# A change to a kernel

A Trainium2 kernel in raw Bass. Each change is traced through the code before it is run; then its result is given, and at the end why.

## The inputs

From the reference program:

~~~python
D_MODEL = 1024
BATCH = 1
SEQ = 512
DEPTH = 1
DEC_BATCH = 1
DEC_SEQ = 1024
PAST_LEN = 128
MIX_WIDTH = D_MODEL
FNET_WIDTH = MIX_WIDTH // 2
FNET_GROUPS = 4
FNET_GROUP_DIM = FNET_WIDTH // FNET_GROUPS
HGRN_WIDTH = MIX_WIDTH - FNET_WIDTH
HGRN_HEADS = 4
HGRN_DK = 128
HGRN_DV = HGRN_WIDTH // HGRN_HEADS
QK_WIDTH = HGRN_HEADS * HGRN_DK
V_WIDTH = HGRN_HEADS * HGRN_DV
IN_WIDTH = FNET_WIDTH + 3 * QK_WIDTH + 2 * V_WIDTH
CHUNK = 64
N_EXPERTS = 16
EC_CAPACITY_FACTOR = 2
D_FF_EXPERT = 2 * D_MODEL
RMS_EPS = 1e-6
kernel_name = "fnet_hgrn2_expert_choice_hybrid_encoder"
_drawn_inputs = setup_inputs
def setup_inputs(seed: int = 0) -> dict:
    key = jax.random.key(seed)
    ks = jax.random.split(key, 15)
    f32 = jnp.float32
    def dense(k, shape, fan_in):
        return jax.random.normal(k, shape, f32) * fan_in ** -0.5
    def gain(k, shape):
        return 1.0 + 0.02 * jax.random.normal(k, shape, f32)
    return {
        "x_prompt": jax.random.normal(ks[0], (BATCH, SEQ, D_MODEL), f32),
        "x_sample": jax.random.normal(ks[1], (DEC_BATCH, DEC_SEQ, D_MODEL), f32),
        "norm_mix": gain(ks[2], (DEPTH, D_MODEL)),
        "w_in": dense(ks[3], (DEPTH, D_MODEL, IN_WIDTH), D_MODEL),
        "w_fnet": dense(ks[4], (DEPTH, FNET_GROUPS, FNET_GROUP_DIM, FNET_GROUP_DIM), FNET_GROUP_DIM),
        "lb_fwd": 1.0 + 0.1 * jax.random.normal(ks[5], (DEPTH, QK_WIDTH), f32),
        "lb_bwd": 1.0 + 0.1 * jax.random.normal(ks[6], (DEPTH, QK_WIDTH), f32),
        "hgrn_out_norm": gain(ks[7], (DEPTH, HGRN_DV)),
        "w_out": dense(ks[8], (DEPTH, MIX_WIDTH, D_MODEL), MIX_WIDTH),
        "norm_ffn": gain(ks[9], (DEPTH, D_MODEL)),
        "w_router": dense(ks[10], (DEPTH, D_MODEL, N_EXPERTS), D_MODEL),
        "w_gate": dense(ks[11], (DEPTH, N_EXPERTS, D_MODEL, D_FF_EXPERT), D_MODEL),
        "w_up": dense(ks[12], (DEPTH, N_EXPERTS, D_MODEL, D_FF_EXPERT), D_MODEL),
        "w_down": dense(ks[13], (DEPTH, N_EXPERTS, D_FF_EXPERT, D_MODEL), D_FF_EXPERT),
        "norm_final": gain(ks[14], (D_MODEL,)),
    }
def setup_inputs(seed=0):
    import zlib
    import numpy as np
    out = dict(_drawn_inputs(seed))
    spreads = {}
    factors = {'norm_mix': 3.246, 'hgrn_out_norm': 5.335, 'norm_ffn': 3.715, 'norm_final': 2.872}
    for name, (base, spread) in spreads.items():
        noise = np.random.default_rng([zlib.crc32(name.encode()), seed]).standard_normal(out[name].shape)
        drawn = base * np.exp(spread * noise) if base else spread * noise
        out[name] = __import__('jax').numpy.asarray(drawn.astype(out[name].dtype))
    for name, factor in factors.items():
        out[name] = (out[name] * factor).astype(out[name].dtype)
    return out
~~~

## The kernel

This version passes the check below. Parts that the changes do not touch are left out, as marked.

~~~python
from contextlib import ExitStack
import concourse.bass as bass
from concourse import mybir
import itertools
import numpy as np
F32 = mybir.dt.float32
F32R = mybir.dt.float32r
U32 = mybir.dt.uint32
U8 = mybir.dt.uint8
ALU = mybir.AluOpType
ACT = mybir.ActivationFunctionType
AX_X = mybir.AxisListType.X
P = 128
D = 1024
KT = D // P
BLK = 512
SEQS = ((0, 512), (512, 1024))
NT = 1536
NB = NT // BLK
TT = NT // P
# ... lines 21 to 29 left out
NE = 16
FF = 2048
CAP_S, CAP_P = 128, 64
CAP = CAP_S + CAP_P
ROWS, PROMPT_ROW = 48, 32
S_SLOTS, P_SLOTS = CAP_S // 8, CAP_P // 8
# ... lines 36 to 42 stand in the diff
STRIPS = [slice(i, i + STRIP) for i in range(0, P, STRIP)]
def list_of(t):
    return next(i for i, (first, tiles, _) in enumerate(LISTS) if first <= t < first + tiles)
def list_rows(i):
    return slice(LISTS[i][2], LISTS[i][2] + NE)
# ... lines 48 to 53 left out
class HeadWeights:
    def __init__(self, nc, sb, sem, w_heads):
        self.nc, self.w_heads = nc, w_heads
# ... lines 57 to 60 left out
        self.hi_done, self.lo_done = sem("w_hi_done"), sem("w_lo_done")
# ... lines 62 to 69 left out
    def high(self, act, m):
        act.wait_ge(self.loaded[m % 2], 16 * (m // 2 + 1))
        self.nc.scalar.copy(self.half(self.hi, m), self.raw[:, m % 2]).then_inc(self.hi_done, 1)
# ... lines 73 to 80 left out
        self.nc, self.u_dram, self.w_fnet, self.channel_dft = nc, u_dram, w_fnet, channel_dft
# ... lines 82 to 90 left out
        self.const_loaded, self.m_filled, self.m_ready = sem("const_loaded_c"), sem("m_filled"), sem("m_ready")
# ... lines 92 to 109 left out
        for first, n in SEQS:
# ... lines 111 to 123 left out
        self.nc, self.x_dram, self.norm_mix, self.identity, self.weights = nc, x_dram, norm_mix, identity, weights
# ... lines 125 to 129 left out
        self.ident = sb("ident_a", [P, P])
# ... lines 131 to 133 left out
        self.eps = sb("eps_a", [P, 1])
        self.x_loaded = [sem(f"x_loaded{i}") for i in range(self.R)]
        self.const_loaded, self.set_up = sem("const_loaded_a"), sem("set_up_a")
        self.squared, self.rooted, self.inverted = sem("x_squared"), sem("x_rooted"), sem("x_inverted")
        self.h_ready, self.transposed = sem("h_ready"), sem("h_transposed")
        self.hi_done, self.lo_done = sem("h_hi_done"), sem("h_lo_done")
# ... lines 140 to 211 left out
def heads_phase(nc, x_dram, norm_mix, weights, lb_params, out_norm, identity, masks, hT_hi, hT_lo, y_dram, u_dram, fourier, y_stored):
    with ExitStack() as ctx:
        sb = lambda n, s, dt=F32: ctx.enter_context(nc.sbuf_tensor(n, s, dt))
# ... lines 215 to 237 left out
        ident = sb("ident_b", [P, P])
# ... lines 239 to 245 left out
        eps = sb("eps_b", [P, 1])
# ... lines 247 to 250 left out
        norm.banks = o_acc + [bank[SC[1]]]
# ... lines 252 to 341 left out
        const_loaded, const_set = sem("const_loaded_b"), sem("const_set_b")
# ... lines 343 to 380 left out
        with nc.Block(no_gpsimd_drain=True) as block:
# ... lines 382 to 548 left out
            def _(dve):
# ... lines 550 to 572 left out
                for ev in timeline:
# ... lines 574 to 641 left out
                    elif kind == "update":
# ... lines 643 to 650 left out
                        else:
                            dve.wait_ge(state_ready[d], done)
                            ins = nc.vector.scalar_tensor_tensor(
# ... lines 654 to 679 left out
            def _(pe):
# ... lines 681 to 700 left out
                for ev in timeline:
# ... lines 702 to 711 left out
                    if kind in ("begin", "proj"):
# ... lines 713 to 716 left out
                        cols = slice(b * BLK, (b + 1) * BLK)
# ... lines 718 to 812 left out
                pe.wait_ge(fourier.const_loaded, 32)
                for f in range(2):
# ... lines 815 to 819 left out
                    last.then_inc(fourier.m_filled, 1)
class ExpertStart:
    RAW = RING = 3
    EARLY = 2
    OTHER_LOADS = 2
    def __init__(self, nc, sb, sem, weights, big_hi, big_lo, early_raw, loaded, rows_loaded):
        self.nc, self.weights, self.big_hi, self.big_lo, self.early_raw = nc, weights, big_hi, big_lo, early_raw
# ... lines 827 to 833 stand in the diff
        raw_width = self.RAW * KT * BLK
        self.raw = wide[:, 0:raw_width].rearrange("p (r k n) -> p r k n", r=self.RAW, k=KT)
        self.xs = wide[0:CAP_S, raw_width:raw_width + D]
        self.rest = wide[:, raw_width + D:]
# ... lines 838 to 840 left out
        self.hi_done, self.lo_done = sem("ew_hi_done"), sem("ew_lo_done")
        self.chosen, self.back, self.tokens_ready = sem("chosen"), sem("turned_back"), sem("tokens_ready")
        self.first_rows_asked, self.gathered = sem("first_rows_asked"), sem("x_gathered")
    def place(self, big, c):
        first = (c + 1) % self.RING * BLK
# ... lines 846 to 857 left out
    def low_early(self, eng, on, c, tiles):
        eng.wait_ge(self.hi_done, c + 1)
        return on.tensor_tensor(self.lo(c)[:, tiles], self.place(self.early_raw, c)[:, tiles],
                                            self.hi(c)[:, tiles].bitcast(F32), ALU.subtract)
# ... lines 862 to 869 left out
def merge_lists(then, nc, best, where, first, count, merged, spare):
# ... lines 871 to 873 left out
    then(nc.vector.tensor_scalar(later_at, where[list_rows(first + 1), count - 1::-1], float(LISTS[first][1] * P), None, ALU.add))
    then(nc.vector.tensor_copy(at, where[rows, 0:count]))
    then(nc.vector.tensor_tensor(is_first, best[rows, 0:count], later_top, ALU.is_ge))
    then(nc.vector.copy_predicated(later_at, is_first, at))
    copies = merged[0].shape[1] // count
    shape = [NE, copies, count]
    top, token = (x.rearrange("e (n c) -> e n c", n=copies) for x in merged)
# ... lines 881 to 887 stand in the diff
    with ExitStack() as ctx:
        sb = lambda n, s, dt=F32: ctx.enter_context(nc.sbuf_tensor(n, s, dt))
# ... lines 890 to 892 left out
        wo_hi, wo_lo, ident = ahead.wo_hi, ahead.wo_lo, ahead.ident
        chosen_rows = ahead.chosen_token[0:NE]
        uT, even, m, folded, FOLD = fourier.u, fourier.even, fourier.m, fourier.folded, fourier.FOLD
        RT, HR = 4, 4
# ... lines 897 to 907 left out
        spare = [sb(f"merge_spare{i}", [NE, CAP_S]) for i in range(3)] + [sb("merge_mask", [NE, CAP_S], U8)]
        merged = ahead.chosen_gate[0:NE], chosen_rows
# ... lines 910 to 917 stand in the diff
        eps = sb("eps_d", [P, 1])
        banks = [pb(f"bank_d{i}", [P, BLK]) for i in range(8)]
        ob = banks[0:4]
        tb = [bank[:].rearrange("p (k t) -> p k t", k=4) for bank in banks[4:6]]
        lg = banks[6][:, 0:NE]
        rt = banks[7][0:LIST_ROWS].rearrange("p (k t) -> p k t", k=CH)
        SS, RMS, RSTD, NMAX, SUM, RSUM = range(6)
        head_pieces = [(GROUPS + h, b) for b in (1, 2, 0) for h in range(HEADS)]
# ... lines 926 to 932 stand in the diff
        def head_raw(n):
# ... lines 934 to 946 left out
        const_loaded, set_up = sem("const_loaded_d"), sem("set_up_d")
        x_loaded = [sem(f"x_loaded_d{i}") for i in range(2)]
        filled, added = sem("out_filled"), sem("x2_ready")
        x2_stored, h_stored = stored
        squared, rooted, inverted, h_ready = sem("x2_squared"), sem("x2_rooted"), sem("x2_inverted"), sem("h2_ready")
# ... lines 952 to 955 left out
        HALF = BLK // 2
        folded_tiles = []
        for first, n in SEQS:
# ... lines 959 to 966 left out
        with nc.Block(no_gpsimd_drain=True) as block:
# ... lines 968 to 995 left out
            def _(pool):
                def load_table(n):
                    if n >= RT:
                        pool.wait_ge(tab_used, n - RT + 1)
                    pool.dma_start(tab[:, n % RT], tables[n]).then_inc(tab_loaded[n % RT], 16)
# ... lines 1001 to 1008 left out
                nc.gpsimd.memset(eps[:], EPS).then_inc(set_up, 1)
# ... lines 1010 to 1012 left out
                pool.dma_start(wr[:], w_router.rearrange("(k p) e -> p k e", p=P)).then_inc(const_loaded, 16)
                pool.dma_start(nf_col[:], norm_ffn_cols).then_inc(const_loaded, 16)
# ... lines 1015 to 1021 stand in the diff
                    if t < TT:
                        row = ORDER[t] * P
                        if t >= 2:
                            pool.wait_ge(x2_stored[t % 2], 16 * (t // 2))
                            pool.wait_ge(h_ready, t - 1)
                            pool.wait_ge(squared, t - 1)
                            pool.wait_ge(transposed, 2 * (t - 1))
                        pool.dma_start(x[:, t % 2], x_dram[row:row + P]).then_inc(x_loaded[t % 2], 16)
                    if t >= 1:
                        s = t - 1
                        row = s * P
                        pool.wait_ge(added, 2 * s + 2)
                        pool.dma_start(acc[row:row + P], x[:, s % 2]).then_inc(x2_stored[s % 2], 16)
                        if t == TT:
                            pool.wait_ge(h_stored, 16 * (TT - 1))
# ... lines 1037 to 1043 left out
            def _(act):
# ... lines 1045 to 1066 left out
                for g in range(GROUPS):
                    nc.scalar.copy(at_piece(big_hi, g, 2), difference[g]).then_inc(y_hi_done, 1)
                def prompt_read(groups):
                    for g in groups:
# ... lines 1071 to 1073 left out
                        nc.scalar.copy(prompt_even[:, g % 2], ob[g][:, 0:HALF]).then_inc(y_read, 1)
                def prompt_high(groups):
                    for g in groups:
                        act.wait_ge(y_summed, 2 * GROUPS + 2 * (g + 1))
                        nc.scalar.copy(at_piece(big_hi, g, 0), ob[g][:]).then_inc(y_hi_done, 1)
                def turned(t):
                    if t >= 1:
                        act.wait_ge(routed, t)
# ... lines 1082 to 1087 stand in the diff
                    if t in WEIGHTS_HIGH:
                        c, tiles, last = WEIGHTS_HIGH[t]
                        for k in range(tiles.start, tiles.stop, 2):
# ... lines 1091 to 1096 stand in the diff
                    nc.scalar.activation(h, x[:, t % 2], ACT.Square, accum_out=stat[:, SS, t:t + 1]).then_inc(squared, 1)
                    if t == S_TILES - 1:
                        prompt_read((0, 1))
                    if t in (S_TILES - 1, TT - 1):
                        turned(t)
                    act.wait_ge(squared, t + 1)
                    nc.scalar.activation(stat[:, RMS, t:t + 1], stat[:, SS, t:t + 1], ACT.Sqrt, scale=1.0 / D,
                                         bias=eps[:]).then_inc(rooted, 1)
                    if t not in (S_TILES - 1, TT - 1):
                        turned(t)
# ... lines 1107 to 1112 stand in the diff
                    nc.scalar.activation(ex[:], lg, ACT.Exp, scale=stat[:, RSTD, t:t + 1], bias=stat[:, NMAX, t:t + 1],
# ... lines 1114 to 1119 stand in the diff
                def then(ins):
                    nonlocal own
                    own += 1
                    ins.then_inc(step, 1)
                    dve.wait_ge(step, own)
                fourier.fold(dve, 1)
                for f in range(2):
                    for t in range(HALF_TILES):
                        i = HALF_TILES * f + t
                        dve.wait_ge(p_hi_done, i + 1)
                        nc.vector.tensor_tensor(p_piece(big_lo, t, f), banks[4 + i % 4][:], p_piece(big_hi, t, f).bitcast(F32),
                                                ALU.subtract).then_inc(p_lo_done, 1)
# ... lines 1132 to 1141 left out
                def prompt_sums(groups):
                    dve.wait_ge(y_filled, 2 * GROUPS + groups[-1] + 1)
                    for g in groups:
                        dve.wait_ge(y_read, GROUPS + g + 1)
                        even_part, odd_part = prompt_even[:, g % 2], ob[g][:, HALF:]
                        nc.vector.tensor_tensor(ob[g][:, 0:HALF], even_part, odd_part, ALU.add).then_inc(y_summed, 1)
                        dve.wait_ge(y_summed, 2 * GROUPS + 2 * g + 1)
                        nc.vector.tensor_tensor(odd_part, even_part, odd_part, ALU.subtract).then_inc(y_summed, 1)
                head_low(range(HEADS))
                for k in range(KT):
                    dve.wait_ge(wo_hi_done, k + 1)
                    nc.vector.tensor_tensor(wo_lo[:, k], wo_raw[k % 4], wo_hi[:, k].bitcast(F32),
                                            ALU.subtract).then_inc(wo_lo_done, 1)
                dve.wait_ge(set_up, 7)
                for g in range(GROUPS):
# ... lines 1157 to 1160 left out
                    nc.vector.tensor_tensor(difference[g], kept[:, g], banks[4 + g][:], ALU.subtract).then_inc(y_summed, 1)
                    dve.wait_ge(y_summed, 2 * g + 1)
                    nc.vector.tensor_tensor(banks[4 + g][:], kept[:, g], banks[4 + g][:], ALU.add).then_inc(y_summed, 1)
                    if g >= 1:
                        low_of(g - 1, 1, g, banks[3 + g][:])
# ... lines 1166 to 1173 stand in the diff
                    for slot in itertools.islice(slots, count):
                        if slot == 0:
                            dve.wait_ge(aff_turned, 1)
                        take_best(then, nc, turned_lists if slot == 0 else table, table, best, where, 0, slot, S_SLOTS)
                        if slot == 0:
                            dve.sem_inc(aff_read, 1)
                        if slot == S_SLOTS - 1:
                            merge_lists(then, nc, best, where, 0, CAP_S, merged, spare)
                            dve.sem_inc(ahead.chosen, 1)
                for t in range(TT):
                    head_low(LATE_HEADS.get(t, ()))
                    dve.wait_ge(x_loaded[t % 2], 16 * (t // 2 + 1))
                    for f in range(2):
                        dve.wait_ge(filled, 2 * t + f + 1)
                        cols = slice(f * BLK, (f + 1) * BLK)
                        nc.vector.tensor_tensor(x[:, t % 2, cols], x[:, t % 2, cols], ob[(2 * t + f) % 4][:], ALU.add)\
                            .then_inc(added, 1)
                    if t == S_TILES - 1:
                        prompt_sums((0, 1))
                    sample_rounds(PAUSES[t][0])
                    if t == TT - 1:
                        dve.wait_ge(ahead.back, 1)
                        nc.vector.tensor_copy(token_of[:, 0:NE, 0], banks[0][:, 0:NE]).then_inc(ahead.tokens_ready, 1)
# ... lines 1197 to 1222 stand in the diff
                        for g in (2, 3):
                            low_of(g, 0, 2 * GROUPS + g + 1, ob[g][:])
                    sample_rounds(PAUSES[t][3])
                dve.wait_ge(aff_turned, 2)
                take_best(then, nc, turned_lists, table, best, where, 2, 0, P_SLOTS)
            @block.tensor
            def _(pe):
                for f in range(2):
                    pe.wait_ge(fourier.m_ready, f + 1)
# ... lines 1232 to 1271 left out
                def prompt_transform(g):
                    pe.wait_ge(added, 2 * (S_TILES - 2) + g + 1)
                    for parity in range(2):
                        cols = slice(parity * HALF, (parity + 1) * HALF)
                        for w in range(2):
# ... lines 1277 to 1280 left out
                            high, low = (tab[:, n % RT, i, cols] for i in range(2))
# ... lines 1282 to 1285 left out
                def product(t, f, tiles):
# ... lines 1287 to 1298 left out
                    for k in tiles:
                        if t % CH == 0 and k < GROUPS:
                            pe.wait_ge(y_lo_done, GROUPS * (t // CH) + k + 1)
                        cols = slice(row, row + P)
# ... lines 1303 to 1307 left out
                def turn_affinities(i):
                    first, tiles, row = LISTS[i]
# ... lines 1310 to 1315 left out
                def turn_rows(t):
                    for f in range(2):
# ... lines 1318 to 1320 left out
                        for k in range(4):
                            cols = slice((4 * f + k) * P, (4 * f + k + 1) * P)
                            last = nc.tensor.transpose(tb[f][:, k], x[:, t % 2, cols], ident[:])
                        last.then_inc(transposed, 1)
                def route(t):
# ... lines 1326 to 1330 left out
                    for k in range(KT):
                        for tokens in STRIPS:
                            last = nc.tensor.matmul(lg[tokens], xT[:, k, tokens], wr[:, k], start=(k == 0), stop=(k == KT - 1),
                                                    skip_group_check=True)
                    last.then_inc(routed, 1)
                EARLY, LATE = K_ORDER[:GROUPS], K_ORDER[GROUPS:]
# ... lines 1337 to 1343 stand in the diff
                        prompt_transform(0)
                        prompt_transform(1)
# ... lines 1346 to 1354 left out
                    if t + 1 < TT:
                        product(t + 1, 0, K_ORDER)
                        product(t + 1, 1, EARLY)
# ... lines 1358 to 1367 stand in the diff
        sb = lambda n, s, dt=F32: ctx.enter_context(nc.sbuf_tensor(n, s, dt))
        sem = lambda n: ctx.enter_context(nc.semaphore(n))
        pb = lambda n, s: ctx.enter_context(nc.psum_tensor(n, s, F32))
        RAW, RING, TB = ahead.RAW, ahead.RING, 4
        FT = FF // P
        UPS = 2 * (FF // BLK)
        TURNS = KT // 2
        STEPS_E = UPS + 2
        FIRST = KT // 2
        S_FIRST = KT // 2
# ... lines 1378 to 1395 left out
        next_token, this_token = ahead.next_token, sb("this_token", [P, 2], U32)
        this_gate = sb("this_gate", [P, 2])
        ident = ahead.ident
# ... lines 1399 to 1403 left out
        tb = [bank[:, 0:2 * CAP].rearrange("p (i c) -> p i c", i=2)
              for bank in (set_a[:, 2], set_a[:, 3], set_b[:, 0], set_b[:, 1])]
        const_loaded = sem("const_loaded_f")
        raw_loaded, hi_done, lo_done = ahead.raw_loaded, ahead.hi_done, ahead.lo_done
# ... lines 1408 to 1413 left out
        turned = sem("turned")
        turned_hi = sem("turned_hi")
        turned_lo = sem("turned_lo")
# ... lines 1417 to 1419 left out
        choosing, chosen, back, tokens_ready = sem("choosing"), ahead.chosen, ahead.back, ahead.tokens_ready
        x2_stored, h_stored = stored
        LAST = NE - 1
        S_TILES = SEQS[1][1] // P
        nw = sb("norm_final_rows", [P, D])
        eps = sb("eps_f", [P, 1])
# ... lines 1426 to 1434 left out
        squared, rooted, inverted, scaled = sem("r_squared"), sem("r_rooted"), sem("r_inverted"), sem("r_scaled")
        rows_stored = sem("r_stored")
        end_gathered, end_summed, end_step = sem("end_gathered"), sem("end_summed"), sem("end_step")
        end_rooted, end_ready, end_stored = (sem(f"end_{n}") for n in ("rooted", "ready", "stored"))
        def row_tile(t):
            return raw[:, t // CH].rearrange("p k n -> p (k n)")[:, t % CH * D:(t % CH + 1) * D]
        pool_passed = sem("pool_passed")
# ... lines 1442 to 1449 stand in the diff
            for i in range(2):
                eng.wait_ge(x2_stored[i], 16 * TT // 2)
# ... lines 1452 to 1459 left out
        def experts(eng, body, first=1):
# ... lines 1461 to 1463 left out
        with nc.Block(no_gpsimd_drain=True) as block:
# ... lines 1465 to 1496 left out
            def _(pool):
# ... lines 1498 to 1505 left out
                for k in range(0, KT, 2):
                    made = ahead.low_early(pool, nc.gpsimd, 1, slice(k, k + 2))
# ... lines 1508 to 1557 left out
            def _(act):
                def split(e, c):
                    act.wait_ge(raw_loaded[c % RAW], (e * (CHUNKS // RAW) + c // RAW + 1) * 16 + ahead.loads(0))
                    act.wait_ge(chunk_done, e * CHUNKS + c + 1)
                    nc.scalar.copy(ahead.hi(c), raw[:, c % RAW]).then_inc(hi_done, 1)
# ... lines 1563 to 1565 left out
                def prompt_lower(c):
                    act.wait_ge(chunk_done, c + 1 + RING)
                    nc.scalar.copy(prompt_h[c], prompt_bank[c][SECOND_HALF]).then_inc(p_lowered, 1)
                def prompt_silu(c):
                    act.wait_ge(p_summed, c + 1)
                    nc.scalar.activation(prompt_h[c][:, GATE], prompt_h[c][:, GATE], ACT.Silu).then_inc(silu_made, 1)
# ... lines 1572 to 1580 stand in the diff
                    else:
                        act.wait_ge(gates_done, e * UPS + c + 1)
                    less, source = ups_low if first else gates_low, up_banks[c % 2][:, first:first + 2]
                    if by_h:
                        nc.scalar.copy(less[:, :, P_HI], source[:, :, H_P_LO])
                        nc.scalar.copy(less[:, :, S_HI], source[:, :, H_S_LO]).then_inc(lowered, 1)
                    else:
                        nc.scalar.copy(less, source[:, :, ALL_LO]).then_inc(lowered, 1)
# ... lines 1589 to 1591 left out
                def h_high(e, c):
                    act.wait_ge(product_made, e * UPS + c + 1)
                    nc.scalar.copy(h[:, 2 * c:2 * c + 2, ALL_HI], ups[:]).then_inc(h_hi_done, 1)
# ... lines 1595 to 1628 left out
                def end_prompt_square(i):
# ... lines 1630 to 1632 left out
                    if i == 0:
                        nc.scalar.activation(end_bias[SECOND_HALF, 1:2], end_ss[FIRST_HALF, 2:3], ACT.Identity, scale=1.0 / D,
                                             bias=eps[FIRST_HALF]).then_inc(end_step, 1)
                    else:
# ... lines 1637 to 1639 left out
                        nc.scalar.copy(end_rms[FIRST_HALF, 1:2], end_rms[SECOND_HALF, 1:2]).then_inc(end_rooted, 1)
                def end_squares(i):
                    end_sample_square(i)
                    end_prompt_square(i)
                act.sem_inc(lowered, 2 * BY_TOKENS)
# ... lines 1645 to 1652 stand in the diff
                sample_silu(0)
                first_x_high(S_FIRST, P_HI)
# ... lines 1655 to 1665 left out
                def body(e, more, first_chunk=0):
                    for c in range(first_chunk, CHUNKS):
# ... lines 1668 to 1692 left out
                        elif c % 2 == 1:
# ... lines 1694 to 1709 left out
                            nc.scalar.activation(ys[:, i * BLK:(i + 1) * BLK], s_bank[i], ACT.Identity,
                                                 scale=this_gate[:, 0:1]).then_inc(ys_ready, 1)
# ... lines 1712 to 1718 stand in the diff
            def _(dve):
                dve.sem_inc(lo_done, RAW)
# ... lines 1721 to 1724 left out
                def scale(tiles):
                    for t in tiles:
                        dve.wait_ge(rooted, t + 1)
                        nc.vector.reciprocal(rstd[:, t:t + 1], rms[:, t:t + 1]).then_inc(inverted, 1)
                        dve.wait_ge(inverted, t + 1)
                        nc.vector.scalar_tensor_tensor(out=row_tile(t), in0=row_tile(t), scalar=rstd[:, t:t + 1], in1=nw[:],
                                                       op0=ALU.mult, op1=ALU.mult).then_inc(scaled, 1)
                def end_sample_sum(e, i):
                    cols = slice(i * BLK, (i + 1) * BLK)
# ... lines 1734 to 1769 left out
                def sample_product(c):
                    dve.wait_ge(silu_made, NTH_SAMPLE[c])
                    nc.vector.tensor_tensor(sample_h[c], sample_h[c], sample_bank[c][0:CAP_S, UP], ALU.mult).then_inc(h_made, 1)
# ... lines 1773 to 1775 left out
                def prompt_product(c):
                    dve.wait_ge(silu_made, NTH_PROMPT[c])
                    dve.wait_ge(p_summed, c + 1)
                    nc.vector.tensor_tensor(prompt_h[c][:, GATE], prompt_h[c][:, GATE], prompt_h[c][:, UP], ALU.mult).then_inc(h_made, 1)
                def turned_h_low(c):
                    dve.wait_ge(h_hi_done, c + 1)
                    pair = slice(2 * c, 2 * c + 2)
# ... lines 1783 to 1792 stand in the diff
                    chosen_steps += 1
                    ins.then_inc(choosing, 1)
# ... lines 1795 to 1803 stand in the diff
                        first_x_low(0, S_HI, H_S_LO)
                p_rows = slice(PROMPT_ROW, ROWS)
                merge_lists(choose, nc, best, where, 2, CAP_P, (chosen_gate[p_rows], chosen_token[p_rows]),
                            (gates[:, 0], ups[:, 0], low, merge_mask))
                dve.sem_inc(chosen, 1)
                dve.wait_ge(back, 3)
                for half, part in enumerate((FIRST_HALF, SECOND_HALF)):
                    nc.vector.tensor_scalar(token_of[part, 0:NE, 1], s_bank[0][part, ROWS + PROMPT_ROW:2 * ROWS], 2.0,
                                            float(2 * SEQS[1][1] + half), ALU.mult, ALU.add).then_inc(tokens_ready, 1)
                for half, part in enumerate((FIRST_HALF, SECOND_HALF)):
                    nc.vector.tensor_scalar(end_row[part], s_bank[0][part, 2 * ROWS - 1:2 * ROWS], 2.0, float(half),
                                            ALU.mult, ALU.add).then_inc(tokens_ready, 1)
                nc.vector.tensor_copy(gate_of[:, :, 0], s_bank[0][:, 0:NE]).then_inc(tokens_ready, 1)
# ... lines 1817 to 1834 left out
                def body(e, more, first_chunk=0):
                    steps = first_chunk
                    def then(ins):
                        nonlocal steps
                        steps += 1
                        ins.then_inc(step, 1)
                        dve.wait_ge(step, e * STEPS_E + steps)
# ... lines 1842 to 1860 left out
                    for c in range(first_chunk, CHUNKS):
# ... lines 1862 to 1893 left out
                        elif c % 2 == 1:
# ... lines 1895 to 1897 left out
                            then(nc.vector.tensor_tensor(yp[part], p_bank[i][part], low[part], ALU.add))
                            dve.sem_inc(down_read, 1)
                            nc.vector.tensor_scalar(yp[part], yp[part], this_gate[part, 1:2], None, ALU.mult)\
# ... lines 1901 to 1907 stand in the diff
            def _(pe):
                def turn_sample(first, use):
                    for i in range(2):
                        col = (first + i * (KT // 2)) * P
                        last = nc.tensor.transpose(tb[use % TB][:, i, 0:CAP_S], xs[:, col:col + P], ident[:])
# ... lines 1913 to 1915 left out
                def turn_x(e, use):
                    pe.wait_ge(gathered, e * 32 + 32)
                    for r in range(KT // 2):
                        turn_sample(r, use + r)
                        turn_prompt(r, use + r).then_inc(turned, 1)
                tiles = [r + i * (KT // 2) for r in range(KT // 2) for i in range(2)]
# ... lines 1922 to 1941 left out
                def up_chunk(e, c, first=False):
                    tiles = [r + i * (KT // 2) for r in range(KT // 2) for i in range(2)] if c == 0 else range(KT)
                    for f in range(4):
# ... lines 1945 to 1957 left out
                        for n, k in enumerate(tiles):
                            if c == f == 0 and n % 2 == 0:
                                pe.wait_ge(turned_lo, S_FIRST + e * TURNS + n // 2 + 1)
                            cols = slice(f * P, (f + 1) * P)
# ... lines 1962 to 2037 left out
                def body(e, more, first=False):
                    for c in range(BY_TOKENS if first else 0, UPS):
                        pe.wait_ge(lo_done, e * CHUNKS + c + 1 + RAW)
                        up_chunk(e, c, first)
                    for c in range(UPS, CHUNKS):
                        half, part = (c - UPS) // 2, c % 2
                        pe.wait_ge(lo_done, e * CHUNKS + c + 1 + RAW)
# ... lines 2045 to 2050 left out
                        if c == UPS + 1 and more:
                            pe.wait_ge(summed, (e + 1) * UPS * 2)
                            turn_x(e + 1, e * TURNS + FIRST)
                body(0, True, first=True)
# ... lines 2055 to 2061 stand in the diff
    acc = nc.dram_tensor("residual", (NT, D), F32, kind="Internal").ap()
    h_dram = nc.dram_tensor("ffn_in", (NT, D), F32, kind="Internal").ap()
    with ExitStack() as ctx:
        sb = lambda n, s, dt=F32: ctx.enter_context(nc.sbuf_tensor(n, s, dt))
        sb("first_line", [P, P // 4])
        big_hi = sb("big_hi", [P, KT, NT], F32R)
        with nc.sbuf_tensor("early_raw", [P, KT, NT], F32) as early_raw:
            pass
        big_lo = sb("big_lo", [P, KT, NT], F32R)
        sem = lambda n: ctx.enter_context(nc.semaphore(n))
        with (nc.sbuf_tensor("fourier_space", [P, KT * P * (1 + 2 * NJ)], F32) as fourier_space,
              nc.sbuf_tensor("fourier_rows", [P, GROUPS, NT], F32) as fourier_rows):
            pass
        fourier = FourierRows(nc, sem, fourier_space, fourier_rows, u_dram, w_fnet, channel_dft)
        y_stored = [sem(f"y_stored{i}") for i in range(5)]
        with ExitStack() as held:
            weights = HeadWeights(nc, lambda n, s, dt=F32: held.enter_context(nc.sbuf_tensor(n, s, dt)),
                                  lambda n: held.enter_context(nc.semaphore(n)), w_heads)
            heads_phase(nc, x, norm_mix, weights, lb_params, out_norm, identity, masks, big_hi, big_lo, y_dram, u_dram, fourier, y_stored)
# ... lines 2081 to 2087 stand in the diff
    s = np.arange(P)
    key, query = s[:, None] % STRIP, np.arange(STRIP)
# ... lines 2090 to 2092 left out
    tables = []
# ... lines 2094 to 2103 left out
    for part in full:
        bits = part.view(np.uint32)
        high = ((bits + 0x800) & np.uint32(0xFFFFF000)).view(np.float32)
        tables.append(np.stack([high, part - high], 1))
    return np.eye(P, dtype=np.float32), masks, channel_dft, np.stack(tables)
def kernel(**inputs):
# ... lines 2110 to 2112 left out
    identity, masks, channel_dft, tables = constants()
# ... lines 2114 to 2119 left out
    arrays = {
        "x": np.concatenate([a["x_prompt"][0], a["x_sample"][0]]),
        "norm_mix": a["norm_mix"][0],
        "w_heads": np.ascontiguousarray(a["w_in"][0].reshape(KT, P, 6, HEADS, P).transpose(3, 1, 2, 0, 4)),
        "w_fnet": np.ascontiguousarray(a["w_fnet"][0].transpose(1, 0, 2)),
        "lb_params": np.ascontiguousarray(
# ... lines 2126 to 2132 stand in the diff
        "norm_final": a["norm_final"],
        "identity": identity, "masks": masks, "channel_dft": channel_dft, "tables": tables,
# ... lines 2135 to 2143 left out
~~~

## The check

Each version is built for the chip and then run in the instruction-level simulator with its race detector on. The run must end, and the outputs must be finite and agree with the reference within bounds. A version can fail by a data race, a semaphore race, a deadlock, NaN or inf, wrong values, a read of memory that it has not written, or a refusal by the build. The simulator fills memory that was never written with NaN and refuses most reads of bytes that still belong to an earlier tile. The race detector takes semaphore waits and drains, with what follows from them, as order. Queue order serves between TensorE's matmuls and transposes, except in the row-tile case below; on another engine it does not order a compute instruction's write after an earlier compute instruction's read, whatever the distance. It also counts as data races, when nothing orders them, two engines on one PSUM bank and 32-partition quadrant, reads included; two matmuls from different row tiles of one tiling mode into one bank and quadrant; and two Pool instructions in which different Q7 cores both read or both write the same 16 partitions, the cores being counted from each operand's start partition. A wait on an engine's compute instruction covers its earlier compute instructions. Most reads of SBUF or PSUM bytes last written under another tensor's name are refused, padding included.

## Change 1, to the kernel above

~~~diff
--- before.py
+++ after.py
@@ -36,7 +36,7 @@
 LINE = 256 // 4
 LISTS = ((0, 4, 0), (4, 4, 32), (8, 2, 64), (10, 2, 96))
 LIST_ROWS = 96 + NE
-PAUSES = ((0, 0, 0, 0),) * 7 + ((0, 0, 0, 3), (1, 3, 1, 0), (1, 2, 1, 0), (1, 2, 0, 0), (1, 0, 0, 0))
+PAUSES = ((0, 0, 0, 0),) * 7 + ((0, 0, 0, 4), (1, 3, 1, 0), (1, 3, 1, 0), (1, 1, 0, 0), (0, 0, 0, 0))
 CHUNKS = 12
 NEAR = 5
 STRIP = 32
@@ -827,7 +827,8 @@
         self.routing = (sb("table", [P, D]), sb("best", [LIST_ROWS, CAP_S]), sb("where", [LIST_ROWS, CAP_S], U32),
                         sb("token_of", [P, NE, 2], U32), sb("gate_of", [P, NE, 2]))
         self.ident = sb("ident_e", [P, P])
-        self.next_token = sb("next_token", [P, LINE], U32)[:, 0:2]
+        next_line = sb("next_token", [P, LINE], U32)
+        self.next_token, self.norm_col = next_line[:, 0:2], next_line[:, 2:2 + KT].bitcast(F32)
         with nc.sbuf_tensor("wide", [P, 2 * KT * D], F32) as wide:
             pass
         self.wo_hi, self.wo_lo = sb("wo_hi", [P, KT, D], F32R), sb("wo_lo", [P, KT, D], F32R)
@@ -881,7 +882,7 @@
     then(nc.vector.tensor_tensor(top, best[rows, 0:count].unsqueeze(1).to_broadcast(shape),
                                  later_top.unsqueeze(1).to_broadcast(shape), ALU.max))
     then(nc.vector.tensor_copy(token, later_at.unsqueeze(1).to_broadcast(shape)))
-def transform_and_output_phase(nc, fourier, tables, w_out, x_dram, norm_ffn, norm_ffn_cols, w_router, identity, y_dram,
+def transform_and_output_phase(nc, fourier, tables, w_out, x_dram, norm_ffn_cols, w_router, identity, y_dram,
                                y_stored, acc, h_dram, stored, ahead, big_hi, big_lo):
     SAMPLE_TABLES, NTAB = 2 * (SEQS[1][1] // 2 // P), 2 * (SEQS[1][1] // 2 // P) + 2
     HALF_TILES = TT // 2
@@ -910,8 +911,7 @@
         ORDER = list(range(CH, TT)) + list(range(CH))
         S_TILES = TT - CH
         K_ORDER = list(range(GROUPS, KT)) + list(range(GROUPS))
-        nf_col = sb("nf_col", [P, KT])
-        nf = sb("nf", [P, D])
+        nf_col = ahead.norm_col
         wr = sb("wr", [P, KT, NE])
         stat = sb("stat_d", [P, 6, TT])
         ex = sb("ex_d", [P, NE])
@@ -926,7 +926,7 @@
         SAMPLE_AT = [(k, b) for k in range(GROUPS) for b in (1, 2)]
         FIRST_SAMPLE = SEQS[0][1] // 2 // P
         WEIGHTS_HIGH = {5: (0, slice(0, 4), False), 6: (0, slice(4, KT), True), 9: (1, slice(0, 4), False), 10: (1, slice(4, KT), True)}
-        WEIGHTS_LOW = {6: slice(0, 4), 7: slice(4, KT)}
+        WEIGHTS_LOW_AT = 6
         LATE_HEADS = {1: (4, 5), 2: (6, 7), 3: (8, 9), 4: (10, 11)}
         def at_piece(big, k, b):
             return big[:, k, b * BLK:(b + 1) * BLK]
@@ -1015,7 +1015,6 @@
                 for n in range(SAMPLE_TABLES, NTAB):
                     load_table(n)
                 pool.dma_start(ident[:], identity).then_inc(const_loaded, 16)
-                pool.dma_start(nf[:], norm_ffn.partition_broadcast(P)).then_inc(const_loaded, 16)
                 pool.wait_ge(head_lo_done, HEADS)
                 pool.wait_ge(wo_lo_done, KT)
                 for t in range(TT + 1):
@@ -1082,6 +1081,9 @@
                     for f in range(2):
                         act.wait_ge(transposed, 2 * t + f + 1)
                         nc.scalar.copy(xT[:, 4 * f:4 * f + 4], tb[f]).then_inc(xT_ready, 1)
+                def normed_row(t):
+                    act.wait_ge(inverted, t + 1)
+                    nc.scalar.activation(h, x[:, t % 2], ACT.Identity, scale=stat[:, RSTD, t:t + 1]).then_inc(h_ready, 1)
                 act.wait_ge(set_up, 7)
                 for t in range(TT):
                     head_high(LATE_HEADS.get(t, ()))
@@ -1091,6 +1093,9 @@
                             made = ahead.high_early(act, c, slice(k, k + 2))
                         if last:
                             made.then_inc(ahead.hi_done, 1)
+                    if t == TT - 1:
+                        act.wait_ge(rooted, t)
+                        nc.scalar.activation(stat[:, RMS, t:t + 1], eps[:], ACT.Sqrt).then_inc(rooted, 1)
                     act.wait_ge(added, 2 * t + 2)
                     if t >= 1:
                         act.wait_ge(h_stored, 16 * t)
@@ -1107,6 +1112,8 @@
                     if t == S_TILES - 1:
                         prompt_high((0, 1))
                         prompt_read((2, 3))
+                    elif t < TT - 1:
+                        normed_row(t)
                     act.wait_ge(negmax, t + 1)
                     if t >= 1:
                         act.wait_ge(soft, t)
@@ -1114,6 +1121,8 @@
                                          accum_out=stat[:, SUM, t:t + 1]).then_inc(exped, 1)
                     if t == S_TILES - 1:
                         prompt_high((2, 3))
+                    if t in (S_TILES - 1, TT - 1):
+                        normed_row(t)
             @block.vector
             def _(dve):
                 own = 0
@@ -1166,8 +1175,8 @@
                 low_of(GROUPS - 1, 1, GROUPS, banks[7][:])
                 for g in range(GROUPS):
                     low_of(g, 2, GROUPS + g + 1, difference[g])
-                dve.wait_ge(const_loaded, 64)
-                then(nc.vector.tensor_tensor(wr[:], wr[:], nf_col[:].unsqueeze(2).to_broadcast([P, KT, NE]), ALU.mult))
+                dve.wait_ge(const_loaded, 48)
+                then(nc.vector.tensor_tensor(wr[:], wr[:], nf_col.unsqueeze(2).to_broadcast([P, KT, NE]), ALU.mult))
                 turned_lists = rt.rearrange("e k t -> e (k t)")
                 slots = iter(range(S_SLOTS))
                 def sample_rounds(count):
@@ -1197,26 +1206,22 @@
                     dve.wait_ge(rooted, t + 1)
                     nc.vector.reciprocal(stat[:, RSTD, t:t + 1], stat[:, RMS, t:t + 1]).then_inc(inverted, 1)
                     dve.wait_ge(inverted, t + 1)
-                    dve.wait_ge(added, 2 * t + 2)
-                    nc.vector.scalar_tensor_tensor(out=h, in0=x[:, t % 2], scalar=stat[:, RSTD, t:t + 1], in1=nf[:],
-                                                   op0=ALU.mult, op1=ALU.mult).then_inc(h_ready, 1)
                     if t == S_TILES - 1:
                         for g in (0, 1):
                             low_of(g, 0, 2 * GROUPS + g + 1, ob[g][:])
-                        prompt_sums((2, 3))
-                    if t in WEIGHTS_LOW and t < S_TILES - 1:
-                        ahead.low_early(dve, nc.vector, 0, WEIGHTS_LOW[t])
+                    if t == WEIGHTS_LOW_AT:
+                        ahead.low_early(dve, nc.vector, 0, slice(0, KT)).then_inc(ahead.lo_done, 1)
                     sample_rounds(PAUSES[t][1])
                     dve.wait_ge(routed, t + 1)
                     then(nc.vector.reduce_max(stat[:, RSUM, t:t + 1], lg, AX_X))
                     nc.vector.tensor_scalar(stat[:, NMAX, t:t + 1], stat[:, RSUM, t:t + 1], stat[:, RSTD, t:t + 1], -1.0,
                                             ALU.mult, ALU.mult).then_inc(negmax, 1)
+                    if t == S_TILES - 1:
+                        prompt_sums((2, 3))
                     sample_rounds(PAUSES[t][2])
                     dve.wait_ge(exped, t + 1)
                     nc.vector.reciprocal(stat[:, RSUM, t:t + 1], stat[:, SUM, t:t + 1]).then_inc(sum_inv, 1)
                     dve.wait_ge(sum_inv, t + 1)
-                    if t in WEIGHTS_LOW and t == S_TILES - 1:
-                        ahead.low_early(dve, nc.vector, 0, WEIGHTS_LOW[t]).then_inc(ahead.lo_done, 1)
                     first, _, row = LISTS[list_of(t)]
                     nc.vector.tensor_scalar(affinity[:, t - first, row:row + NE], ex[:], stat[:, RSUM, t:t + 1], None, ALU.mult).then_inc(soft, 1)
                     if t == S_TILES - 1:
@@ -1337,7 +1342,7 @@
                 for tiles in (EARLY, LATE):
                     for f in range(2):
                         product(0, f, tiles)
-                pe.wait_ge(const_loaded, 64)
+                pe.wait_ge(const_loaded, 48)
                 pe.wait_ge(y_lo_done, GROUPS)
                 for t in range(TT):
                     if t == S_TILES - 1:
@@ -1358,10 +1363,10 @@
                     turn_rows(t)
                     if t + 1 < TT:
                         product(t + 1, 1, LATE)
+                    else:
+                        pe.wait_ge(ahead.chosen, 1)
+                        nc.tensor.transpose(banks[0][:, 0:NE], chosen_rows, ident[0:NE, 0:NE]).then_inc(ahead.back, 1)
                     route(t)
-                pe.wait_ge(ahead.chosen, 1)
-                pe.wait_ge(added, 2 * (TT - 2) + 1)
-                nc.tensor.transpose(banks[0][:, 0:NE], chosen_rows, ident[0:NE, 0:NE]).then_inc(ahead.back, 1)
                 turn_affinities(len(LISTS) - 1)
 def experts_phase(nc, weights, norm_final, h_dram, acc, stored, outs, ahead):
     with ExitStack() as ctx:
@@ -1442,8 +1447,6 @@
         S_HI, S_LO = slice(0, CAP_S), slice(CAP, CAP + CAP_S)
         P_HI, P_LO = slice(CAP_S, CAP), slice(CAP + CAP_S, 2 * CAP)
         ALL_HI, ALL_LO = slice(0, CAP), slice(CAP, 2 * CAP)
-        def x_pair(r):
-            return slice(r, r + KT // 2 + 1, KT // 2)
         H_S_LO, H_P_BOTH, H_P_LO = slice(2 * P, 3 * P), slice(P, 2 * P), slice(CAP, 2 * P)
         def rows_are_stored(eng):
             eng.wait_ge(h_stored, 16 * TT)
@@ -1572,9 +1575,11 @@
                 def turned_h_high(c):
                     act.wait_ge(h_turned, c + 1)
                     nc.scalar.copy(h[:, 2 * c:2 * c + 2, ALL_HI], h_bank[c]).then_inc(h_hi_done, 1)
-                def high(dst, tiles, use):
-                    act.wait_ge(turned, S_FIRST + use + 1)
-                    nc.scalar.copy(dst[:, tiles, ALL_HI], tb[use % TB]).then_inc(turned_hi, 1)
+                def high(r, use, cols=ALL_HI):
+                    act.wait_ge(turned, use + 1)
+                    for i, k in enumerate((r, r + KT // 2)):
+                        made = nc.scalar.activation(x[:, k, cols], tb[use % TB][:, i, cols], ACT.Identity, scale=ahead.norm_col[:, k:k + 1])
+                    made.then_inc(turned_hi, 1)
                 def lower(e, c, first, by_h=False):
                     if first:
                         act.wait_ge(chunk_done, e * CHUNKS + c + 1 + RING)
@@ -1645,8 +1650,7 @@
                 act.sem_inc(silu_ready, BY_TOKENS)
                 def first_x_high(first, cols):
                     for r in range(KT // 2):
-                        act.wait_ge(turned, first + r + 1)
-                        nc.scalar.copy(x[:, x_pair(r), cols], tb[r][:, :, cols]).then_inc(turned_hi, 1)
+                        high(r, first + r, cols)
                 rows_are_stored(act)
                 first_x_high(0, S_HI)
                 split(0, 2)
@@ -1712,7 +1716,7 @@
                             other_product(e, i)
                             if i == 0 and more:
                                 for r in range(KT // 2):
-                                    high(x, x_pair(r), e * TURNS + FIRST + r)
+                                    high(r, S_FIRST + e * TURNS + FIRST + r)
                 body(0, True, first_chunk=BY_TOKENS)
                 experts(act, body)
             @block.vector
@@ -1783,10 +1787,13 @@
                     for cols, at in ((S_HI, H_S_LO), (P_HI, H_P_LO)):
                         last = nc.vector.tensor_tensor(h[:, pair, at], h_bank[c][:, :, cols], h[:, pair, cols].bitcast(F32), ALU.subtract)
                     last.then_inc(h_lo_done, 1)
-                def lows(dst, tiles, use):
-                    dve.wait_ge(turned_hi, S_FIRST + use + 1)
-                    nc.vector.tensor_tensor(dst[:, tiles, ALL_LO], tb[use % TB], dst[:, tiles, ALL_HI].bitcast(F32),
-                                            ALU.subtract).then_inc(turned_lo, 1)
+                def lows(r, use, hi_cols=ALL_HI, lo_cols=ALL_LO):
+                    dve.wait_ge(turned_hi, use + 1)
+                    for i, k in enumerate((r, r + KT // 2)):
+                        made = nc.vector.scalar_tensor_tensor(out=x[:, k, lo_cols], in0=tb[use % TB][:, i, hi_cols],
+                                                              scalar=ahead.norm_col[:, k:k + 1], in1=x[:, k, hi_cols].bitcast(F32),
+                                                              op0=ALU.mult, op1=ALU.subtract)
+                    made.then_inc(turned_lo, 1)
                 chosen_steps = 0
                 def choose(ins):
                     nonlocal chosen_steps
@@ -1795,9 +1802,7 @@
                     dve.wait_ge(choosing, chosen_steps)
                 def first_x_low(first, hi_cols, lo_cols):
                     for r in range(KT // 2):
-                        dve.wait_ge(turned_hi, first + r + 1)
-                        nc.vector.tensor_tensor(x[:, x_pair(r), lo_cols], tb[r][:, :, hi_cols],
-                                                x[:, x_pair(r), hi_cols].bitcast(F32), ALU.subtract).then_inc(turned_lo, 1)
+                        lows(r, first + r, hi_cols, lo_cols)
                 for slot in range(1, P_SLOTS):
                     take_best(choose, nc, table, table, best, where, 2, slot, P_SLOTS)
                     if slot == X_SAMPLE_AFTER:
@@ -1901,7 +1906,7 @@
                                 .then_inc(yp_ready, 1)
                             if i == 0 and more:
                                 for r in range(KT // 2):
-                                    lows(x, x_pair(r), e * TURNS + FIRST + r)
+                                    lows(r, S_FIRST + e * TURNS + FIRST + r)
                 body(0, True, first_chunk=BY_TOKENS)
                 experts(dve, body)
             @block.tensor
@@ -2055,7 +2060,7 @@
                 with pe.Fori(1, NE - 1) as e:
                     body(e, True)
                 body(LAST, False)
-def encoder(nc, x, norm_mix, w_heads, w_fnet, lb_params, out_norm, w_out, norm_ffn, norm_ffn_cols, w_router, expert_weights,
+def encoder(nc, x, norm_mix, w_heads, w_fnet, lb_params, out_norm, w_out, norm_ffn_cols, w_router, expert_weights,
             norm_final, identity, masks, channel_dft, tables, out_prompt, out_sample):
     y_dram = nc.dram_tensor("mixer_y", (HEADS, P, NT), F32, kind="Internal").ap()
     u_dram = nc.dram_tensor("fnet_u", (GROUPS, P, NT), F32, kind="Internal").ap()
@@ -2081,7 +2086,7 @@
         ahead = ExpertStart(nc, sb, sem, expert_weights, big_hi, big_lo, early_raw, [sem(f"weights_loaded{i}") for i in range(4)],
                             [sem(f"rows_loaded{i}") for i in range(CH)])
         stored = [sem(f"x2_stored{i}") for i in range(2)], sem("h2_stored")
-        transform_and_output_phase(nc, fourier, tables, w_out, x, norm_ffn, norm_ffn_cols, w_router, identity, y_dram, y_stored,
+        transform_and_output_phase(nc, fourier, tables, w_out, x, norm_ffn_cols, w_router, identity, y_dram, y_stored,
                                    acc, h_dram, stored, ahead, big_hi, big_lo)
         experts_phase(nc, expert_weights, norm_final, h_dram, acc, stored, (out_prompt, out_sample), ahead)
 def constants():
@@ -2126,7 +2131,6 @@
             np.stack([a["lb_fwd"][0].reshape(HEADS, P), a["lb_bwd"][0].reshape(HEADS, P)]).transpose(2, 0, 1)),
         "out_norm": a["hgrn_out_norm"].reshape(P, 1),
         "w_out": a["w_out"][0],
-        "norm_ffn": a["norm_ffn"][0],
         "norm_ffn_cols": np.ascontiguousarray(a["norm_ffn"][0].reshape(KT, P).T),
         "w_router": a["w_router"][0],
         "expert_weights": weights,
~~~

### Trace

1. The diff in order.
   - `PAUSES`: sample selection rounds per tile move.
   - `ExpertStart`: `norm_col` takes columns 2:10 of the 64-word `next_token` line, bitcast to F32.
   - Transform phase: `nf` goes, and `nf_col` becomes `ahead.norm_col`. `WEIGHTS_LOW` becomes one call at t=6.
   - Pool: one constant load goes, so `const_loaded` totals 48.
   - ACT: `normed_row` writes `h` and increments `h_ready`. A dummy `Sqrt` at t=TT-1 writes `stat[RMS]` and increments `rooted`.
   - DVE: the `h` product goes and `prompt_sums((2, 3))` moves past `negmax`.
   - PE: the transpose into `banks[0]` moves before `route(11)` and loses its `added` wait.
   - Experts: `high` and `lows` scale by `norm_col` per k tile.
   - Host: the `norm_ffn` argument goes.

2. `PAUSES`. The sums are t=7: 4, t=8: 5, t=9: 5, t=10: 2, so 16 = `S_SLOTS` (128/8). Slot 15 falls in `PAUSES[10][1]`, and there `merge_lists` runs and `chosen` rises. Slot 0 still comes at t=7's last position, behind `aff_turned` 1. All 16 rounds run.

3. `norm_col`. The DMA `pool.dma_start(nf_col[:], norm_ffn_cols)` writes [128, 8] F32 into the `next_token` tensor, and later reads use that same tensor. The selected token pair uses columns 0:2, so the bytes are disjoint. Could the new home still hold Fourier data when the DMA lands? The Fourier space is released before `ahead` is allocated, so an overlap is possible. The Pool lines before the `wr` load are left out, as is the layout inside `FourierRows`, so the printed text does not decide this.

4. `const_loaded`. The printed loads are `wr`, `nf_col` and `ident`: 3 × 16 = 48. Both DVE and PE wait for 48, and the old count was 64 with `nf`. This agrees.

5. `normed_row`. ACT already waits `added` 2t+2 and `h_stored` 16t before `Square` writes `h`, then waits `squared` t+1 before the root. Its `inverted` t+1 wait covers `RSTD`. For t=0 the order is Square, Sqrt, turned, `inverted` 1, h. Pool reloads x slot t%2 after `h_ready` t-1, which is the reader of tile t-2 (t=2 needs 1). DVE raises `inverted` before it waits `routed`, so there is no cycle. At t=7 and t=11 the row is made after the exponential. The order holds, given a correct `inverted`.

6. `prompt_sums((2, 3))` at t=7. ACT runs `prompt_high((0, 1))` and `prompt_read((2, 3))`, then waits `negmax` 8. DVE waits `routed` 8, makes `negmax`, sums groups 2 and 3, then waits `exped` 8. ACT makes the exponential and then waits `y_summed` in `prompt_high((2, 3))`, which DVE already supplied. Does PE need those sums before `route(7)`? PE's t=7 lines are partly left out. The old order already had `low_of` for groups 2 and 3 after the `exped` wait, so `route(7)` could not depend on their lows. No cycle appears.

7. The PE transpose into `banks[0]`. The removed wait was `added` 21, for tile 10's f=0 read of `ob[0]` (20 % 4 = 0). The remaining wait is `chosen` 1. DVE raises `chosen` in t=10 after tile 10's additions, with `then` waits between, and such a wait covers earlier DVE instructions. Tile 11 fills `ob[2]` and `ob[3]` (22 % 4, 23 % 4). DVE waits `back` at t=11 after adding tile 11, and `turn_rows(11)` needs only what has been produced by then. This closes on `dve.sem_inc(ahead.chosen, 1)`.

8. The dummy root at t=11. ACT does `act.wait_ge(rooted, t)`, so `rooted` is 11 from tiles 0 to 10. Then `nc.scalar.activation(stat[:, RMS, t:t + 1], eps[:], ACT.Sqrt).then_inc(rooted, 1)` makes it 12. Later comes the real `Sqrt` of `stat[:, SS, 11]`, also with `.then_inc(rooted, 1)`, making 13. Did the consumer's count move? DVE still has `dve.wait_ge(rooted, t + 1)`, which is 12 at t=11. For t=0 the wait is 1 and the real root gives 1; for t=5 it is 6 and 6. Only at t=11 does the dummy supply the awaited value.

9. Does anything else order the real root before DVE's reciprocal? In t=11 DVE adds the two halves (`added` 24), waits `back`, copies `token_of`, waits `rooted` 12 and reads `stat[:, RMS, 11:12]`. `back` needs `turn_rows(11)` and `chosen`, neither of which needs ACT's root of tile 11. ACT meanwhile waits `added` 24, runs `Square`, does `turned(11)` with its `transposed` waits and two copies, waits `squared` 12, and only then writes RMS[11]. No printed edge runs from that write to the read, nor from the read to that write. The engines are separate instruction streams that only semaphores order, as the Trainium skill's architecture overview says.

10. Is this a semaphore race instead? Both increments come from ACT. The real root follows a wait on `squared` 12, whose `Square` came after the dummy, so the dummy is complete first. The value 12 is thus always the dummy's, and the wait is not ambiguous. The fault lies in the data: an ACT write and a DVE read of the same four bytes per partition, unordered. If DVE wins, tile 11 is scaled by about 1/sqrt(sqrt(EPS)) and its affinities are wrong as well.

11. Low weights at t=6. ACT raises `hi_done` in t=6 before waiting `added` 14. DVE's `low_early` waits `hi_done` 1 and now does all 8 tiles at once. No cycle.

12. Experts. Old `high` waited `S_FIRST + use + 1` and used `tb[use % 4]`; now `use` includes `S_FIRST` = 4, which leaves the slot unchanged. First sample: waits 1 to 4. First prompt: 5 to 8. Each `high` has two activations and one increment on the last, and waiting on it covers the first. In `lows`, one tensor input is PSUM and the other SBUF, with a [P, 1] fp32 scalar, which is legal. The result is scaled input minus high part, as needed. The router already has the gain folded into `wr`, so dropping it from `h` and restoring it here is consistent.

13. Weighing. Step 9 is certain in structure on every schedule: the last tile's `rooted` wait is met one increment early, leaving the real RMS write unordered with DVE's reciprocal. Wrong values are a consequence, and the race detector should name the access pair first. The Fourier overlap of step 3 is only possible. The forecast is a data race on `stat[:, RMS, 11]`.

Verdict before the run: it fails with a data race (chance of passing: 4 in 100).

### Result

The version failed with a data race.

~~~text
RaceCondition: Single-core race (core 0)
WRITE(stat_d) without proper synchronization with prior op READ(stat_d) which is DVE instruction #836, but this WRITE is only synchronized with DVE instructions through #834.
Prior Instruction I-8557 : DVE Reciprocal wait:S[x2_rooted]>=12 out=[dt.float32@stat_d_set+35:[[72, 128], [1, 1]]] in=[dt.float32@stat_d_set+23:[[72, 128], [1, 1]]]  update:S[x2_inverted]++1
Current Instruction I-8092 : ACT Activation wait:S[x2_squared]>=12 out=[dt.float32@stat_d_set+23:[[72, 128], [1, 1]]] in=[dt.float32@stat_d_set+11:[[72, 128], [1, 1]], dt.float32@eps_d_set:[[1, 128], [1, 1]], 0.0009765625, 0] func=ActivationFunctionType.Sqrt  update:S[x2_rooted]++1
~~~

## Trying a fix

Step 8 found the extra count and step 9 the missing order: DVE #836, reading `stat_d` offset 23 on `x2_rooted` >= 12, is released by the dummy root, so ACT I-8092 writes unordered. Only the real root may supply that twelfth increment; the dummy must not increment.

~~~diff
--- before.py
+++ after.py
@@ -1096,5 +1096,5 @@
                     if t == TT - 1:
                         act.wait_ge(rooted, t)
-                        nc.scalar.activation(stat[:, RMS, t:t + 1], eps[:], ACT.Sqrt).then_inc(rooted, 1)
+                        nc.scalar.activation(stat[:, RMS, t:t + 1], eps[:], ACT.Sqrt)
                     act.wait_ge(added, 2 * t + 2)
                     if t >= 1:
~~~

`rooted` again reaches 12 only through the real root, so the reciprocal follows it. The dummy's write to the same bytes stays ordered: the real root waits for `squared` 12, whose `Square` comes after the dummy, and that wait covers it. No other printed wait needs 13. The remaining risk is a fault in the experts phase, whose `high` and `lows` counts recount cleanly but which the stopped run likely did not reach. Chance of passing: 82 in 100.

The patched version passed the check.

The run confirms that one increment per tile closes the race, and that no later fault shows in the simulator; the patched version was not run on a chip. The patch cures the fault and gives up no part of the change: the early root stays. "the dummy must not increment" is too strong, since a DVE wait for 13 at tile 11 would also name the real root. The other hunks passed only together.

## Why change 1 failed

The rule that decides the case is in the code's count: a wait must not be met before the producer that it stands for has made its increment. Before the change each tile added exactly one root increment, so `dve.wait_ge(rooted, t + 1)` always stood for tile t's own root.

A chip could be harmed too (not run): an early reciprocal takes the root of `eps` in place of tile 11's RMS, giving a wrong scale for `h` and the affinities.

The trace in hindsight. Steps 8, 9 and 10 decided it, and their counts and their finding of an unordered pair hold.

Step 10 has one false phrase: "scaled by about 1/sqrt(sqrt(EPS))". The extra root writes sqrt(EPS) and the reciprocal gives 1/sqrt(EPS), about 1000 for the reference's 1e-6.

Step 3 left the reuse of Fourier bytes by `norm_col` open on left-out lines. The patched version keeps that placement and passes, so the doubt is settled for the simulator, not for a chip. Step 6 rested partly on left-out PE lines and on the older order; the pass supports its finding of no deadlock. The patched version also keeps the moved transpose of step 7 and the scaled copies of step 12.

To carry over. When an extra instruction increments a semaphore that another engine awaits by tile number, recount the awaited value at that tile. Check that the count cannot reach it before the producer's own increment has arrived.
